# A change to a kernel

A Trainium2 kernel in Tile. Each change is traced through the code before it is run; then its result is given, and at the end why.

## The inputs

From the reference program:

~~~python
D_MODEL = 2048
BATCH = 1
SEQ = 256
DEPTH = 2
N_HEADS = 8
HEAD_DIM = 128
ATTN_W = N_HEADS * HEAD_DIM
CONV_CH = D_MODEL // 2
CONV_K = 31
FFN_HIDDEN = ((8 * D_MODEL // 3 + 255) // 256) * 256
PLE_DIM = 256
Q_BLOCK = 128
EPS = 1e-6
IN_COLS = 2 * CONV_CH + 3 * ATTN_W + N_HEADS + 2 * D_MODEL
NEG_INF = -1e30
kernel_name = "hybrid_conformer_fox_gated_trunk"
_drawn_inputs = setup_inputs
def setup_inputs(seed: int = 0) -> dict:
    key = jax.random.key(seed)
    ks = jax.random.split(key, 20)
    f32 = jnp.float32
    def w(k, shape, fan_in):
        return jax.random.normal(k, shape, f32) * (fan_in ** -0.5)
    def gain(k, shape):
        return 1.0 + 0.02 * jax.random.normal(k, shape, f32)
    return {
        "x": jax.random.normal(ks[0], (BATCH, SEQ, D_MODEL), f32),
        "p": jax.random.normal(ks[1], (DEPTH, BATCH, SEQ, PLE_DIM), f32),
        "norm_mix_g": gain(ks[2], (DEPTH, D_MODEL)),
        "w_in": w(ks[3], (DEPTH, D_MODEL, IN_COLS), D_MODEL),
        "b_forget": 2.0 + 0.1 * jax.random.normal(ks[4], (DEPTH, N_HEADS), f32),
        "conv_w": w(ks[5], (DEPTH, CONV_K, CONV_CH), CONV_K),
        "conv_b": 0.02 * jax.random.normal(ks[6], (DEPTH, CONV_CH), f32),
        "conv_ln_g": gain(ks[7], (DEPTH, CONV_CH)),
        "conv_ln_b": 0.02 * jax.random.normal(ks[8], (DEPTH, CONV_CH), f32),
        "w_conv_out": w(ks[9], (DEPTH, CONV_CH, D_MODEL), CONV_CH),
        "w_attn_out": w(ks[10], (DEPTH, ATTN_W, D_MODEL), ATTN_W),
        "w_out": w(ks[11], (DEPTH, D_MODEL, D_MODEL), D_MODEL),
        "norm_ffn_g": gain(ks[12], (DEPTH, D_MODEL)),
        "w_gate_up": w(ks[13], (DEPTH, D_MODEL, 2 * FFN_HIDDEN), D_MODEL),
        "w_down": w(ks[14], (DEPTH, FFN_HIDDEN, D_MODEL), FFN_HIDDEN),
        "norm_ple_g": gain(ks[15], (DEPTH, D_MODEL)),
        "w_ple_gate": w(ks[16], (DEPTH, D_MODEL, D_MODEL), D_MODEL),
        "w_ple_proj": w(ks[17], (DEPTH, PLE_DIM, D_MODEL), PLE_DIM),
        "final_g": gain(ks[18], (D_MODEL,)),
    }
def setup_inputs(seed=0):
    import zlib
    import numpy as np
    out = dict(_drawn_inputs(seed))
    spreads = {}
    factors = {'norm_mix_g': 4.308,
     'b_forget': 3.949,
     'conv_b': 3.081,
     'conv_ln_g': 5.787,
     'conv_ln_b': 6.8,
     'norm_ffn_g': 3.315,
     'norm_ple_g': 8.0,
     'final_g': 2.844}
    for name, (base, spread) in spreads.items():
        noise = np.random.default_rng([zlib.crc32(name.encode()), seed]).standard_normal(out[name].shape)
        drawn = base * np.exp(spread * noise) if base else spread * noise
        out[name] = __import__('jax').numpy.asarray(drawn.astype(out[name].dtype))
    for name, factor in factors.items():
        out[name] = (out[name] * factor).astype(out[name].dtype)
    return out
~~~

## The kernel

This version passes the check below.

~~~python
import math
from collections import deque
from contextlib import ExitStack
import concourse.bass as bass
import concourse.tile as tile
from concourse import mybir
from concourse._compat import with_exitstack
from concourse.masks import make_identity
F32 = mybir.dt.float32
F32R = mybir.dt.float32r
AF = mybir.ActivationFunctionType
ALU = mybir.AluOpType
AX = mybir.AxisListType
P = 128
D = 2048
S = 256
L = 2
H = 8
HD = 128
CH = 1024
CK = 31
FF = 5632
EPS = 1e-6
NEG = -1e30
KD = D // P
KC = CH // P
N4 = D // 512
NV = 3 * KD + KC * CK + 3 * KC
FFN_PARTS = (3, 4, 4)
PAIRS = 28
WARM = 10
RAWS = 8
FAST = (2, 1)
CONV = 7
PAUSE = 2 * CONV, lambda: None
GLU, VALUE, KEY, QUERY, GATE_A, GATE_B = (0, 2), (4, 5), (6, 8), (7, 9), 10, 14
@with_exitstack
def trunk(ctx, tc, xT, xR, pT, wI, wF, wC, wA, wOut, wGU, wD, wPG, wPP, vec, bF, gF, out):
    nc = tc.nc
    pool = lambda name, bufs, **kw: ctx.enter_context(tc.tile_pool(name=name, bufs=bufs, **kw))
    const = pool("const", 1)
    pairs = pool("pairs", PAIRS)
    raws = pool("raws", RAWS)
    whs = pool("whs", 5)
    wls = pool("wls", 5)
    tmps = pool("tmps", 4)
    keep = pool("keep", 2)
    pmm = pool("pmm", 2, space=bass.MemoryType.PSUM)
    pms = pool("pms", 4, space=bass.MemoryType.PSUM)
    act, dve, pe = nc.scalar, nc.vector, nc.tensor
    uid = iter(range(1 << 30))
    def pair(dtype=F32):
        return pairs.tile([P, 2, 512], dtype, tag="pair", name=f"pair{next(uid)}")
    def tmp():
        return tmps.tile([P, 512], F32, tag="tmp", name=f"tmp{next(uid)}")
    def small(n=2):
        return keep.tile([P, 16], F32, tag="small", name=f"small{next(uid)}", bufs=8)[:, :n]
    def bank_mm():
        return pmm.tile([P, 2, 512], F32, tag="mm", name=f"mm{next(uid)}")
    def bank_ms():
        return pms.tile([P, 512], F32, tag="ms", name=f"ms{next(uid)}")
    turns = deque()
    tasks = deque()
    background = deque()
    credit = [0]
    def run():
        for _ in range(len(turns)):
            turns.popleft()()
        if tasks:
            tasks.popleft()()
    def fill(n):
        credit[0] += n
        while background and credit[0] > 0:
            cost, op = background.popleft()
            credit[0] -= cost
            op()
        if not background:
            credit[0] = 0
    xt = const.tile([P, 2, D], F32, tag="xt", name="xt")
    vecs = const.tile([P, L * NV], F32, tag="vecs", name="vecs")
    bfs = const.tile([P, L, H], F32, tag="bfs", name="bfs")
    ident = const.tile([P, P], F32, tag="ident", name="ident")
    make_identity(nc, ident)
    ones = const.tile([P, P], F32, tag="ones", name="ones")
    nc.gpsimd.memset(ones, 1.0)
    inv_c = const.tile([P, 1], F32, tag="inv_c", name="inv_c")
    nc.gpsimd.memset(inv_c, 1.0 / CH)
    mean_c = const.tile([P, P], F32, tag="mean_c", name="mean_c")
    nc.gpsimd.memset(mean_c, 1.0 / CH)
    mhalf = const.tile([P, 2], F32, tag="mhalf", name="mhalf")
    nc.gpsimd.memset(mhalf, -0.5)
    upper = const.tile([P, S], F32, tag="upper", name="upper")
    nc.gpsimd.memset(upper, 1.0)
    nc.gpsimd.affine_select(
        out=upper[:, :P], in_=upper[:, :P], compare_op=ALU.is_ge, fill=0.0, base=0,
        pattern=[[1, P]], channel_multiplier=-1,
    )
    cmask = const.tile([P, S], F32, tag="cmask", name="cmask")
    nc.gpsimd.memset(cmask, 0.0)
    nc.gpsimd.affine_select(
        out=cmask[:, P:], in_=cmask[:, P:], compare_op=ALU.is_ge, fill=NEG, base=0,
        pattern=[[-1, P]], channel_multiplier=1,
    )
    nident = const.tile([P, P], F32R, tag="nident", name="nident")
    lf = const.tile([P, 2, P], F32, tag="lf", name="lf")
    nc.gpsimd.memset(lf, 0.0)
    def fetch(src):
        raw = raws.tile([P, 2, 512], F32, tag="raw", name=f"raw{next(uid)}")
        nc.sync.dma_start(raw.rearrange("p k n -> p (k n)"), src)
        return raw
    def split(raw):
        h = whs.tile([P, 2, 512], F32R, tag="wh", name=f"wh{next(uid)}")
        l = wls.tile([P, 2, 512], F32R, tag="wl", name=f"wl{next(uid)}")
        act.activation(h, raw, AF.Copy)
        dve.tensor_tensor(l, raw, h.bitcast(F32), op=ALU.subtract)
        recent[0] = h
        return h, l
    recent = [None]
    def fetch_first(src, hook):
        parts = []
        for half in range(2):
            raw = raws.tile([P, 2, 512], F32, tag="raw", name=f"raw{next(uid)}")
            h = whs.tile([P, 2, 512], F32R, tag="wh", name=f"wh{next(uid)}")
            l = wls.tile([P, 2, 512], F32R, tag="wl", name=f"wl{next(uid)}")
            c = half * 1024
            if half == 0:
                for k in range(2):
                    nc.scalar.dma_start(raw[:, k, :], src[:, k * 512 : (k + 1) * 512])
                warm()
                hook()
            else:
                nc.sync.dma_start(raw.rearrange("p k n -> p (k n)"), src[:, c : c + 1024])
            for k in range(2):
                act.activation(h[:, k, :], raw[:, k, :], AF.Copy)
                dve.tensor_tensor(l[:, k, :], raw[:, k, :], h[:, k, :].bitcast(F32), op=ALU.subtract)
            parts.append((h, l))
        return parts
    class Sum:
        def __init__(self, n, bank):
            self.n, self.left, self.bank = n, n, bank
        @property
        def t(self):
            return self.bank()
        def add(self, xh, xl, wh, wl):
            start = self.left == self.n
            self.left -= 1
            pe.matmul(self.t, lhsT=xh, rhs=wh, start=start, stop=False)
            pe.matmul(self.t, lhsT=xh, rhs=wl, start=False, stop=False)
            pe.matmul(self.t, lhsT=xl, rhs=wh, start=False, stop=self.left == 0)
    def once(make):
        made = []
        def get():
            if not made:
                made.append(make())
            return made[0]
        return get
    def sums_of_blocks(n1, n2=None):
        t = once(bank_mm)
        return t, Sum(n1, lambda: t()[:, 0, :]), Sum(n1 if n2 is None else n2, lambda: t()[:, 1, :])
    def plain(sums, xs, k0, parts, blocks=range(2)):
        h, l = parts
        for kk in range(2):
            for b in blocks:
                xh, xl = xs[k0 + kk]
                sums[b].add(xh(b), xl(b), h[:, kk, :], l[:, kk, :])
    def await_x(xs, ks):
        while not all(k in xs for k in ks):
            assert turns or tasks
            run()
    def chunk(groups, xs, hook=None):
        n = sum(len(ks) for _, ks in groups)
        if n == 2:
            sums = [Sum(n, once(bank_ms)) for _ in range(2)]
        else:
            t, *sums = sums_of_blocks(n)
        for src, ks in groups:
            if hook is not None:
                parts = fetch_first(src, hook)
                hook = None
            else:
                parts = [split(fetch(src[:, o * 512 : (o + 2) * 512])) for o in range(0, len(ks), 2)]
            await_x(xs, ks)
            for j, p in enumerate(parts):
                plain(sums, xs, ks[2 * j], p)
            run()
            fill(CONV)
        return t() if n > 2 else [b.t for b in sums]
    def fast_chunks(fast, w1, w2, xs, ks, first, by_block=None):
        nf, nk = 2 * len(fast), 4 * len(ks)
        p1, q5, q6, q7 = (Sum(nf, once(bank_ms)) for _ in range(4))
        c1, c11, c12 = sums_of_blocks(nf + nk)
        c2, c21, c22 = sums_of_blocks(nf + nk, nk)
        left = deque()
        for w, sums in ((w1, (c11, c12)), (w2, (c21, c22))):
            for g, k0 in enumerate(ks):
                for half in range(2):
                    left.append((w[len(fast) + g][:, half * 1024 : (half + 1) * 1024], sums, k0 + 2 * half))
        state = dict(quiet=True)
        def go(n=1):
            for _ in range(n):
                src, sums, k0 = left.popleft()
                parts = split(fetch(src))
                await_x(xs, (k0, k0 + 1))
                plain(sums, xs, k0, parts)
                fill(CONV // 2 + len(left) % 2)
                if not state["quiet"]:
                    run()
        def product(to, operand, raw):
            h, l = split(raw)
            xh, xl = operand
            for kk in range(2):
                to.add(xh(kk), xl(kk), h[:, kk, :], l[:, kk, :])
        add = lambda o, a, b: dve.tensor_tensor(o, a, b, op=ALU.add)
        sub = lambda o, a, b: dve.tensor_tensor(o, a, b, op=ALU.subtract)
        u1, u2 = pair(), pair()
        for g, f in enumerate(fast):
            a11, sm = fetch(w1[g][:, :1024]), fetch(w2[g][:, :1024])
            nc.gpsimd.dma_start(sm.rearrange("p k n -> p (k n)"), w1[g][:, :1024], accum_op=ALU.add)
            a22, a12 = fetch(w2[g][:, 1024:]), fetch(w1[g][:, 1024:])
            product(p1, f(B11), a11)
            product(c21, f(N4X), a22)
            go()
            product(c11, f(B21), a12)
            if len(left) > 2 * len(ks):
                go()
            product(q7, f(T3), sm)
            add(sm, sm, a22)
            product(q6, f(T2), sm)
            sub(a11, sm, a11)
            product(q5, f(M1), a11)
            add(a12, a12, sm)
            product(c12, f(B22), a12)
        act.activation(u1[:, 0, :], p1.t, AF.Copy)
        sub(u1[:, 1, :], u1[:, 0, :], q6.t)
        add(u2[:, 0, :], u1[:, 1, :], q7.t)
        add(u1[:, 1, :], u1[:, 1, :], q5.t)
        add(u2[:, 1, :], u2[:, 0, :], q5.t)
        state["quiet"] = False
        go(len(left) - 2 * len(ks))
        add(u1, u1, c1())
        first(u1)
        if by_block is None:
            go(len(left))
            sub(u2, c2(), u2)
            return u2
        go(len(left) - 4)
        held = [(split(fetch(src)), k0) for src, _, k0 in left]
        for b, c in enumerate((c21, c22)):
            for parts, k0 in held:
                plain([c, c], xs, k0, parts, [b])
            sub(u2[:, b, :], c.t, u2[:, b, :])
            by_block(b, u2)
    def by_four(w, n=N4):
        return [(w[g], range(4 * g, 4 * g + 4)) for g in range(n)]
    def halves(o, src, scale=None):
        hi, lo = o[..., :S], o[..., S:]
        if scale is None:
            act.activation(hi, src, AF.Copy)
            dve.tensor_tensor(lo, src, hi.bitcast(F32), op=ALU.subtract)
        else:
            act.activation(hi, src, AF.Copy, scale=scale)
            dve.scalar_tensor_tensor(lo, src, scale, hi.bitcast(F32), op0=ALU.mult, op1=ALU.subtract)
    def turned(src):
        for half in range(2):
            pt = bank_ms()
            for kk in range(2):
                for b in range(2):
                    c = (2 * half + kk) * P
                    pe.transpose(pt[:, kk * S + b * P : kk * S + (b + 1) * P], src(b)[:, c : c + P], ident)
            yield half, pt.rearrange("p (k s) -> p k s", k=2)
    def by_blocks(o):
        return (lambda b: o[:, b * P : (b + 1) * P]), (lambda b: o[:, S + b * P : S + (b + 1) * P])
    B11, B12, B21, B22, M1, T2, T3, N4X = range(8)
    class Fast:
        def __init__(self):
            self.f = [pair().rearrange("p a (n k s) -> p (a n) k s", n=2, k=2) for _ in range(2)]
        def take(self, half, pt, gains=None):
            src = pt.rearrange("p k (b s) -> p b k s", b=2)
            to = self.f[0][:, 2 * half : 2 * half + 2]
            if gains is None:
                act.activation(to, src, AF.Copy)
            else:
                for kk in range(2):
                    act.activation(to[:, :, kk, :], src[:, :, kk, :], AF.Copy, scale=gains[kk])
            if half == 1:
                self.make()
        def make(self):
            f = lambda n: self.f[n // 4][:, n % 4]
            sub = lambda o, a, b, op: dve.tensor_tensor(f(o), f(a), f(b), op=op)
            sub(M1, B11, B12, ALU.subtract)
            sub(T2, M1, B22, ALU.add)
            sub(T3, B22, B12, ALU.subtract)
            sub(N4X, B21, T2, ALU.subtract)
            self.h, self.l = [], []
            for t in self.f:
                h, l = (pair(F32R).rearrange("p a b -> p (a b)") for _ in range(2))
                t = t.rearrange("p n k s -> p (n k s)")
                act.activation(h, t, AF.Copy)
                dve.tensor_tensor(l, t, h.bitcast(F32), op=ALU.subtract)
                self.h.append(h.rearrange("p (n k s) -> p n k s", n=4, k=2))
                self.l.append(l.rearrange("p (n k s) -> p n k s", n=4, k=2))
            self.f = None
        def __call__(self, which):
            h, l = self.h[which // 4][:, which % 4], self.l[which // 4][:, which % 4]
            return (lambda kk: h[:, kk, :]), (lambda kk: l[:, kk, :])
        def column_tiles(self):
            for k in range(4):
                j, kk = divmod(k, 2)
                yield (
                    lambda b, j=j, kk=kk: self.h[0][:, 2 * j + b, kk, :],
                    lambda b, j=j, kk=kk: self.l[0][:, 2 * j + b, kk, :],
                )
        def both(self):
            for k in range(4):
                j, kk = divmod(k, 2)
                yield self.h[0][:, 2 * j : 2 * j + 2, kk, :], self.l[0][:, 2 * j : 2 * j + 2, kk, :]
    def operand(xs, k0, src, fast=None):
        for half, pt in turned(src):
            if fast is not None:
                fast.take(half, pt)
                continue
            o = pair(F32R)
            halves(o, pt)
            for kk in range(2):
                xs[k0 + 2 * half + kk] = by_blocks(o[:, kk, :])
        if fast is not None:
            xs.update(zip(range(k0, k0 + 4), fast.column_tiles()))
    class Norm:
        def __init__(self, gcol, fast=0):
            self.gcol, self.xs, self.tiles = gcol, {}, {}
            self.fast = [Fast() for _ in range(fast)]
            self.ss = small(8)
        def gain(self, k):
            return vecs[:, self.gcol + k : self.gcol + k + 1]
        def squares(self, n, blocks=range(2)):
            for b in blocks:
                act.activation(
                    tmp(), xt[:, b, n * 512 : (n + 1) * 512], AF.Square,
                    accum_out=self.ss[:, b * 4 + n : b * 4 + n + 1],
                )
        def turn(self, n):
            for half, pt in turned(lambda b: xt[:, b, n * 512 : (n + 1) * 512]):
                if n < len(self.fast):
                    self.fast[n].take(half, pt, [self.gain(4 * n + 2 * half + kk) for kk in range(2)])
                    if half == 1:
                        self.xs.update(zip(range(4 * n, 4 * n + 4), self.fast[n].column_tiles()))
                    continue
                o = pair(F32R)
                for kk in range(2):
                    k = 4 * n + 2 * half + kk
                    halves(o[:, kk, :], pt[:, kk, :], self.gain(k))
                    self.tiles[k] = o[:, kk, :]
                    self.xs[k] = by_blocks(self.tiles[k])
        def finish(self, blocks=2, b=0):
            if b == 0:
                self.rt = keep.tile([P, 2], F32, tag="rt", name=f"rt{next(uid)}", bufs=3)
            ms = small(blocks)
            ss = self.ss[:, 4 * b : 4 * (b + blocks)]
            dve.tensor_reduce(ms, ss.rearrange("p (b n) -> p b n", b=blocks), axis=AX.X, op=ALU.add)
            dve.tensor_scalar(ms, ms, 1.0 / D, EPS, op0=ALU.mult, op1=ALU.add)
            nc.gpsimd.tensor_tensor(self.rt[:, b : b + blocks], ms, mhalf[:, :blocks], op=ALU.pow)
        def r(self, b):
            return self.rt[:, b : b + 1]
    def advance(norm, n):
        norm.squares(n)
        turns.append(lambda: norm.turn(n))
        if n == N4 - 1:
            norm.finish()
    def rstd_c(q):
        ps = [bank_ms() for _ in range(2)]
        ms = small()
        for b in range(2):
            pe.matmul(ps[b][:, :1], lhsT=q[:, b * P : (b + 1) * P], rhs=inv_c, start=True, stop=True)
        for b in range(2):
            dve.tensor_scalar(ms[:, b : b + 1], ps[b][:, :1], EPS, None, op0=ALU.add)
        rt = small()
        nc.gpsimd.tensor_tensor(rt, ms, mhalf, op=ALU.pow)
        ps2 = bank_ms()
        dg = tmp()
        dve.tensor_scalar(dg[:, :P], ident, rt[:, 0:1], None, op0=ALU.mult)
        act.activation(dg[:, P:S], ident, AF.Copy, scale=rt[:, 1:2])
        pe.matmul(ps2[:, :S], lhsT=ones, rhs=dg[:, :S], start=True, stop=True)
        rb = keep.tile([P, S], F32, tag="lsum", name=f"rb{next(uid)}", bufs=1)
        act.activation(rb, ps2[:, :S], AF.Copy)
        return rb
    norm = Norm(0)
    xin = [pair() for _ in range(4)]
    def load_x(q, lo=0, hi=4):
        nc.sync.dma_start(
            xin[q].rearrange("p a b -> p (a b)")[:, lo * S : hi * S],
            xT[:, 4 * q + lo : 4 * q + hi, :].rearrange("p k s -> p (k s)"),
        )
    def take(q, lo=0, hi=4):
        for k in range(lo, hi):
            if k % 2 == 0:
                o = pair(F32R)
                norm.tiles[4 * q + k], norm.tiles[4 * q + k + 1] = o[:, 0, :], o[:, 1, :]
            norm.xs[4 * q + k] = by_blocks(norm.tiles[4 * q + k])
            halves(
                norm.tiles[4 * q + k], xin[q].rearrange("p a b -> p (a b)")[:, k * S : (k + 1) * S],
                norm.gain(4 * q + k),
            )
    load_x(0, 0, 2)
    nc.sync.dma_start(vecs[:, :KD], vec[:, :KD])
    def warm():
        act.activation(small(), ones[:, :2], AF.Copy)
        t = bank_ms()
        for _ in range(WARM):
            pe.matmul(t[:, :P], lhsT=ones, rhs=ones, start=True, stop=True)
    def hook():
        load_x(0, 2, 4)
        take(0)
    def early():
        norm.fast = [Fast()]
        for j in range(2):
            norm.fast[0].take(
                j, xin[0][:, j, :].rearrange("p (k s) -> p k s", k=2), [norm.gain(2 * j + kk) for kk in range(2)]
            )
        norm.xs.update(enumerate(norm.fast[0].column_tiles()))
    def rest(q):
        def go():
            take(q)
            load_x(q + 1) if q < 3 else None
            turns.append(rest(q + 1) if q < 3 else lambda: late(0))
        return go
    def late(b):
        if b < 2:
            act.activation(xt[:, b, :1], recent[0][:, 0, :1], AF.Copy)
            nc.sync.dma_start(xt[:, b, :], xR[:, b, :])
            turns.append(lambda: late(b + 1))
            return
        nc.sync.dma_start(vecs[:, KD:], vec[:, KD:])
        nc.sync.dma_start(bfs, bF.rearrange("l h -> (l h)").partition_broadcast(P))
        for n in range(N4):
            norm.squares(n)
        norm.finish()
        turns.append(early)
    for i in range(L):
        base = i * NV
        g_ffn, g_ple, c_w = base + KD, base + 2 * KD, base + 3 * KD
        c_b = c_w + KC * CK
        c_lg, c_lb = c_b + KC, c_b + 2 * KC
        col = lambda n: vecs[:, n : n + 1]
        def project(c, hook=None):
            return chunk(by_four(wI[i, c]), norm.xs, hook)
        u, cv = [], []
        def conv_ops(cs):
            for j in range(CK):
                for c in cs:
                    def op(c=c, j=j):
                        w = col(c_w + c * CK + j)
                        if j == 0:
                            dve.tensor_scalar(
                                cv[c], u[c][:, :S], w, col(c_b + c), op0=ALU.mult, op1=ALU.add
                            )
                        else:
                            dve.scalar_tensor_tensor(
                                cv[c], u[c][:, j : j + S], w, cv[c], op0=ALU.mult, op1=ALU.add,
                            )
                    yield 1, op
        def conv_in(hh, us):
            for half, pt in turned(lambda b: us[:, b, :]):
                for kk in range(2):
                    c = len(u)
                    uc = pairs.tile([P, 2, 512], F32, tag="pair", name=f"pair{next(uid)}") if c % 3 == 0 else None
                    if uc is not None:
                        conv_in.tile = uc.rearrange("p a b -> p (a b)")
                    uc = conv_in.tile[:, (c % 3) * 320 : (c % 3) * 320 + CK - 1 + S]
                    nc.gpsimd.memset(uc[:, : CK - 1], 0.0)
                    act.activation(uc[:, CK - 1 :], pt[:, kk, :], AF.Copy)
                    u.append(uc)
                    if c % 4 == 0:
                        conv_in.out = pair()
                    cv.append(conv_in.out[:, (c % 4) // 2, (c % 2) * S : (c % 2 + 1) * S])
                c = len(u)
                background.extend(conv_ops([c - 2, c - 1]))
        for hh in range(2):
            first = i == 0 and hh == 0
            if first:
                turns.append(lambda: (load_x(1), turns.append(rest(1))))
            pa = project(GLU[hh], hook if first else None)
            at, gt = pair(), pair()
            act.activation(at, pa, AF.Copy)
            pg = project(GLU[hh] + 1)
            for b in range(2):
                act.activation(gt[:, b, :], pg[:, b, :], AF.Sigmoid, scale=norm.r(b))
                dve.scalar_tensor_tensor(
                    at[:, b, :], at[:, b, :], norm.r(b), gt[:, b, :], op0=ALU.mult, op1=ALU.mult
                )
            turns.append(lambda hh=hh, at=at: conv_in(hh, at))
        wf = tmps.tile([P, KD, H], F32, tag="tmp", name=f"wf{next(uid)}")
        nc.sync.dma_start(wf, wF[i].rearrange("p (k h) -> p k h", h=H))
        wfc = tmps.tile([P, KD, 2, H], F32R, tag="tmp", name=f"wfc{next(uid)}")
        act.activation(wfc[:, :, 0, :], wf, AF.Copy)
        dve.tensor_tensor(wfc[:, :, 1, :], wf, wfc[:, :, 0, :].bitcast(F32), op=ALU.subtract)
        fls = tmp()
        chs = keep.tile([P, 512], F32R, tag="chs", name=f"chs{next(uid)}", bufs=1)
        ct = keep.tile([P, 16], F32, tag="ct", name=f"ct{next(uid)}", bufs=1)
        def logits():
            pf = bank_ms()
            lhsT = lambda k: wfc[:, k].rearrange("p a h -> p (a h)")
            for k in range(4, KD):
                pe.matmul(pf[:16, :], lhsT=lhsT(k), rhs=norm.tiles[k], start=(k == 4), stop=False)
            for k, (hi, lo) in enumerate(norm.fast[0].both()):
                pe.matmul(pf[:16, :S], lhsT=lhsT(k), rhs=hi, start=False, stop=False)
                pe.matmul(pf[:16, S:], lhsT=lhsT(k), rhs=lo, start=False, stop=(k == 3))
            act.activation(fls[:16, :], pf[:16, :], AF.Copy)
        def log_forget():
            pf = bank_ms()
            for b in range(2):
                for n in range(2):
                    c = b * 32 + n * 16
                    pe.transpose(
                        pf[:, c : c + 16], fls[:16, n * S + b * P : n * S + (b + 1) * P], ident[:16, :16]
                    )
            fl = small(16)
            dve.tensor_reduce(
                fl.rearrange("p (b h) -> p b h", h=H),
                pf[:, :64].rearrange("p (b m h) -> p b h m", b=2, h=H), axis=AX.X, op=ALU.add,
            )
            for b in range(2):
                dve.scalar_tensor_tensor(
                    fl[:, b * H : (b + 1) * H], fl[:, b * H : (b + 1) * H], norm.r(b), bfs[:, i, :],
                    op0=ALU.mult, op1=ALU.add,
                )
            ab = small(16)
            dve.tensor_scalar(ab, fl, -1.0, None, op0=ALU.mult)
            dve.tensor_tensor(ab, ab, fl, op=ALU.min)
            e = small(16)
            act.activation(e, ab, AF.Exp)
            z = small(16)
            dve.tensor_scalar(z, e, 2.0, None, op0=ALU.add)
            dve.reciprocal(z, z)
            dve.tensor_tensor(z, z, e, op=ALU.mult)
            z2 = small(16)
            dve.tensor_tensor(z2, z, z, op=ALU.mult)
            s = small(16)
            dve.tensor_scalar(s, z2, 1.0 / 17, 1.0 / 15, op0=ALU.mult, op1=ALU.add)
            for m in range(13, 0, -2):
                dve.tensor_tensor(s, s, z2, op=ALU.mult)
                dve.tensor_scalar(s, s, 1.0 / m, None, op0=ALU.add)
            dve.tensor_tensor(s, s, z, op=ALU.mult)
            dve.tensor_scalar(fl, fl, 0.0, None, op0=ALU.min)
            for b in range(2):
                sl = slice(b * H, (b + 1) * H)
                dve.scalar_tensor_tensor(lf[:, b, :H], s[:, sl], -2.0, fl[:, sl], op0=ALU.mult, op1=ALU.add)
        def running_sums():
            pc = bank_ms()
            pe.matmul(pc[:, :S], lhsT=lf[:, 0, :], rhs=upper, start=True, stop=False)
            pe.matmul(pc[:, P:S], lhsT=lf[:, 1, :], rhs=upper[:, :P], start=False, stop=True)
            halves(chs, pc[:, :S])
            pt0 = bank_ms()
            pe.matmul(pt0[:, :H], lhsT=upper[:, :P], rhs=lf[:, 0, :H], start=True, stop=True)
            act.activation(ct[:, :H], pt0[:, :H], AF.Copy)
            pt1 = bank_ms()
            pe.matmul(pt1[:, :H], lhsT=upper[:, P:], rhs=lf[:, 0, :H], start=True, stop=False)
            pe.matmul(pt1[:, :H], lhsT=upper[:, :P], rhs=lf[:, 1, :H], start=False, stop=True)
            act.activation(ct[:, H:], pt1[:, :H], AF.Copy)
        tasks.extend([logits, log_forget, lambda: None, running_sums])
        v = []
        for gq in range(2):
            pv_ = project(VALUE[gq])
            t = pair()
            for b in range(2):
                act.activation(t[:, b, :], pv_[:, b, :], AF.Copy, scale=norm.r(b))
            v.append(t)
        if i == 0:
            act.activation(nident, ident, AF.Copy, scale=-1.0)
        rq = keep.tile([P, 2], F32, tag="rq", name=f"rq{next(uid)}", bufs=1)
        dve.tensor_scalar(rq, norm.rt, 1.0 / math.sqrt(HD), None, op0=ALU.mult)
        kT, qT = {}, {}
        o_att = {}
        o_pairs = {}
        def by_column(c, to, h0, r):
            pp = project(c)
            t = pair()
            for b in range(2):
                act.activation(t[:, b, :], pp[:, b, :], AF.Copy, scale=r[:, b : b + 1])
            def turn():
                for half, pt in turned(lambda b: t[:, b, :]):
                    if half == 0:
                        turn.o = pair()
                    act.activation(turn.o[:, half, :], pt.rearrange("p k s -> p (k s)"), AF.Copy)
                    for kk in range(2):
                        to[h0 + 2 * half + kk] = turn.o[:, half, kk * S : (kk + 1) * S]
            turns.append(turn)
        def scores(hd):
            st = {}
            def sc():
                q, kt = qT[hd], kT[hd]
                st["p"] = tmp()
                for b in range(2):
                    n = (b + 1) * P
                    ps = bank_ms()
                    pe.matmul(ps[:, :n], lhsT=q[:, b * P : n], rhs=kt[:, :n], start=True, stop=False)
                    row = nident[:, hd : hd + 1].to_broadcast([P, P])
                    pe.matmul(ps[:, :n], lhsT=row, rhs=chs[:, S : S + n], start=False, stop=False)
                    pe.matmul(ps[:, :n], lhsT=row, rhs=chs[:, :n], start=False, stop=True)
                    t = st["p"][:, b * P : b * P + n]
                    dve.scalar_tensor_tensor(
                        t, ps[:, :n], ct[:, b * H + hd : b * H + hd + 1],
                        cmask[:, S - n :], op0=ALU.add, op1=ALU.add,
                    )
                    nm = small(3)
                    dve.tensor_reduce(nm[:, 0:1], t, axis=AX.X, op=ALU.max, negate=True)
                    act.activation(t, t, AF.Exp, bias=nm[:, 0:1], accum_out=nm[:, 1:2])
                    dve.reciprocal(nm[:, 2:3], nm[:, 1:2])
                    dve.tensor_scalar(t, t, nm[:, 2:3], None, op0=ALU.mult)
            def tr():
                pr = st["p"]
                pt = bank_ms()
                for n in range(3):
                    pe.transpose(pt[:, n * P : (n + 1) * P], pr[:, n * P : (n + 1) * P], ident)
                tt = tmp()
                act.activation(tt[:, : S + P], pt[:, : S + P], AF.Copy)
                st["t"] = tt
            def pv():
                tt = st["t"]
                po = bank_ms()
                vh = v[hd // 4]
                hs = slice((hd % 4) * HD, (hd % 4 + 1) * HD)
                pe.matmul(po[:, :S], lhsT=vh[:, 0, hs], rhs=tt[:, :S], start=True, stop=False)
                pe.matmul(po[:, P:S], lhsT=vh[:, 1, hs], rhs=tt[:, S : S + P], start=False, stop=True)
                if hd % 2 == 0:
                    o_pairs[hd // 2] = pair(F32R)
                o = o_pairs[hd // 2][:, hd % 2, :]
                halves(o, po[:, :S])
                o_att[hd] = by_blocks(o)
            return sc, tr, pv
        def attend(h0):
            heads = [scores(h0 + n) for n in range(4)]
            for n in range(4 + 2):
                if n >= 2:
                    tasks.append(heads[n - 2][2])
                if 1 <= n <= 4:
                    tasks.append(heads[n - 1][1])
                if n < 4:
                    tasks.append(heads[n][0])
        for hh in range(2):
            by_column(KEY[hh], kT, 4 * hh, norm.rt)
            by_column(QUERY[hh], qT, 4 * hh, rq)
            turns.append(lambda hh=hh: attend(4 * hh))
        o_conv = {}
        def conv_norm():
            sm = tmp()
            yield 1, lambda: dve.tensor_tensor(sm[:, :S], cv[0], cv[1], op=ALU.add)
            for c in range(2, KC):
                yield 1, lambda c=c: dve.tensor_tensor(sm[:, :S], sm[:, :S], cv[c], op=ALU.add)
            yield PAUSE
            ps = bank_ms()
            sq = keep.tile([P, S], F32, tag="lsum", name=f"lsum{next(uid)}", bufs=1)
            def center(c):
                if c == 0:
                    pe.matmul(ps[:, :S], lhsT=mean_c, rhs=sm[:, :S], start=True, stop=True)
                dve.scalar_tensor_tensor(cv[c], ps[:, :S], -1.0, cv[c], op0=ALU.mult, op1=ALU.add)
                if c == 0:
                    act.activation(sq, cv[c], AF.Square)
                else:
                    t = tmp()[:, :S]
                    act.activation(t, cv[c], AF.Square)
                    dve.tensor_tensor(sq, sq, t, op=ALU.add)
            for c in range(KC):
                yield 2, lambda c=c: center(c)
            r = {}
            def stat():
                r["rb"] = rstd_c(sq)
            yield PAUSE
            yield 6, stat
            def finish(c):
                t = cv[c]
                dve.tensor_tensor(t, t, r["rb"], op=ALU.mult)
                z = tmp()[:, :S]
                act.activation(z, t, AF.Sigmoid, scale=col(c_lg + c), bias=col(c_lb + c))
                dve.tensor_scalar(t, t, col(c_lg + c), col(c_lb + c), op0=ALU.mult, op1=ALU.add)
                dve.tensor_tensor(t, t, z, op=ALU.mult)
                if c % 2 == 0:
                    r["o"] = pair(F32R)
                o = r["o"][:, c % 2, :]
                halves(o, t)
                o_conv[c] = by_blocks(o)
            for c in range(KC):
                yield 4, lambda c=c: finish(c)
        def lazy(gen):
            it = gen()
            def step():
                f = next(it, None)
                if f is not None:
                    credit[0] -= f[0]
                    f[1]()
                    background.appendleft((0, step))
            return 0, step
        background.append(lazy(conv_norm))
        def sigmoids(c):
            ts = []
            def gate(t):
                for b in range(2):
                    act.activation(t[:, b, :], t[:, b, :], AF.Sigmoid, scale=norm.r(b))
                ts.append(t)
            gate(fast_chunks(norm.fast, wI[i, c], wI[i, c + 1], norm.xs, (4, 8, 12), gate))
            return ts
        def gated_by(t, pp):
            dve.tensor_tensor(t, t, pp, op=ALU.mult)
        y_att = sigmoids(GATE_B) + sigmoids(GATE_B + 2)
        while tasks:
            run()
        for n in range(N4):
            gated_by(y_att[n], chunk(by_four(wA[i, n], 2), o_att))
        merged = {}
        fast_merged = Fast()
        for n in range(N4):
            if n % 2 == 0:
                gate_a = sigmoids(GATE_A + n)
            if n == 0:
                while background:
                    fill(9)
            t = gate_a[n % 2]
            gated_by(t, chunk(by_four(wC[i, n], 2), o_conv))
            dve.tensor_tensor(t, t, y_att[n], op=ALU.add)
            turns.append(
                lambda n=n, t=t: operand(merged, 4 * n, lambda b: t[:, b, :], fast_merged if n == 0 else None)
            )
        def residual(n, acc):
            xc = xt[:, :, n * 512 : (n + 1) * 512]
            dve.tensor_tensor(xc, xc, acc, op=ALU.add)
        norm = Norm(g_ffn, fast=max(FAST))
        def onto_x(norm, n):
            def go(y):
                residual(n, y)
                if norm is not None:
                    advance(norm, n)
            return go
        for n in range(0, N4, 2):
            onto_x(norm, n + 1)(
                fast_chunks([fast_merged], wOut[i, n], wOut[i, n + 1], merged, (4, 8, 12), onto_x(norm, n))
            )
        after = Norm(g_ple, fast=1)
        c0 = 0
        for part, nch in enumerate(FFN_PARTS):
            hid = {}
            fast_hid = Fast()
            for c in range(c0, c0 + nch):
                w1, w2 = wGU[i, 2 * c], wGU[i, 2 * c + 1]
                o = pair() if c == 0 else None
                def gate(g):
                    nonlocal o
                    if o is None:
                        o = g
                    for b in range(2):
                        act.activation(o[:, b, :], g[:, b, :], AF.Silu, scale=norm.r(b))
                if c == 0:
                    gate(chunk(by_four(w1), norm.xs))
                    up = chunk(by_four(w2), norm.xs)
                else:
                    nf = FAST[c % len(FAST)]
                    up = fast_chunks(norm.fast[:nf], w1, w2, norm.xs, range(4 * nf, KD, 4), gate)
                for b in range(2):
                    dve.scalar_tensor_tensor(
                        o[:, b, :], up[:, b, :], norm.r(b), o[:, b, :], op0=ALU.mult, op1=ALU.mult
                    )
                turns.append(
                    lambda c=c, o=o, hid=hid, fast=fast_hid if c == c0 else None:
                    operand(hid, 4 * c, lambda b: o[:, b, :], fast)
                )
            for n in range(0, N4, 2):
                await_x(hid, (4 * c0,))
                on = after if part == len(FFN_PARTS) - 1 else None
                onto_x(on, n + 1)(
                    fast_chunks(
                        [fast_hid], wD[i, n][c0 : c0 + nch], wD[i, n + 1][c0 : c0 + nch], hid,
                        range(4 * c0 + 4, 4 * c0 + 4 * nch, 4), onto_x(on, n),
                    )
                )
            c0 += nch
            if part == len(FFN_PARTS) - 2:
                pin = tmp().rearrange("p (k s) -> p k s", k=2)
                nc.sync.dma_start(pin, pT[i])
                po = pair(F32R)
                halves(po, pin)
                ps = {k: by_blocks(po[:, k, :]) for k in range(2)}
        norm = after
        last = i == L - 1
        if last:
            gb = [pair().rearrange("p a b -> p (a b)") for _ in range(2)]
            for n in range(2):
                nc.sync.dma_start(gb[n], gF[n * 1024 : (n + 1) * 1024].partition_broadcast(P))
        after = Norm(0 if last else (i + 1) * NV, fast=int(not last))
        e = []
        def embed(n, y, blocks):
            xc = xt[:, blocks, n * 512 : (n + 1) * 512]
            for b in range(2)[blocks]:
                act.activation(y[:, b, :], y[:, b, :], AF.Sigmoid, scale=norm.r(b))
            y = y[:, blocks, :]
            dve.tensor_tensor(y, y, e[n][:, blocks, :], op=ALU.mult)
            dve.tensor_tensor(xc, xc, y, op=ALU.add)
            for b in range(2)[blocks]:
                if last:
                    after.squares(n, [b])
                    if n == N4 - 1:
                        after.finish(1, b)
                    xb = xt[:, b, n * 512 : (n + 1) * 512]
                    dve.tensor_tensor(xb, xb, gb[n // 2][:, (n % 2) * 512 : (n % 2 + 1) * 512], op=ALU.mult)
        def embedded(n):
            def go(y):
                embed(n, y, slice(0, 2))
                if not last:
                    advance(after, n)
            return go
        def end(b, y):
            embed(N4 - 1, y, slice(b, b + 1))
            for o in range(0, D, 512):
                xc = xt[:, b, o : o + 512]
                if o % 1024 == 0:
                    dve.tensor_scalar(xc, xc, after.r(b), None, op0=ALU.mult)
                    nc.sync.dma_start(out[:, b, o : o + 512], xc)
                else:
                    act.activation(xc, xc, AF.Copy, scale=after.r(b))
                    nc.scalar.dma_start(out[:, b, o : o + 512], xc)
        for n in range(0, N4, 2):
            for m in range(2):
                e.append(pair())
                for b, t in enumerate(chunk([(wPP[i, n + m], range(2))], ps)):
                    act.activation(e[n + m][:, b, :], t, AF.Copy)
            ending = last and n == N4 - 2
            y = fast_chunks(
                norm.fast, wPG[i, n], wPG[i, n + 1], norm.xs, (4, 8, 12), embedded(n),
                by_block=end if ending else None,
            )
            if not ending:
                embedded(n + 1)(y)
        norm = after
def kernel(**inputs):
    import numpy as np
    import concourse.bacc as bacc
    from concourse.bass_utils import run_bass_kernel_spmd
    a = {k: np.asarray(v) for k, v in inputs.items()}
    def chunks(w):
        kk, n = w.shape
        return w.reshape(kk // 512, 4, P, n // 512, 512).transpose(3, 0, 2, 1, 4).reshape(n // 512, kk // 512, P, 2048)
    def cols(v):
        return v.reshape(-1, P).T
    wI, wF, wC, wA, wOut, wGU, wD, wPG, wPP, vec = ([] for _ in range(10))
    for i in range(L):
        w = a["w_in"][i]
        c = lambda lo: chunks(w[:, lo : lo + 512])[0]
        wI.append(np.stack(
            [c(lo) for lo in (0, 1024, 512, 1536, 4096, 4608, 3072, 2048, 3584, 2560)]
            + [c(5128 + 512 * n) for n in range(8)]
        ))
        wF.append(w[:, 5120:5128].reshape(KD, P, H).transpose(1, 0, 2).reshape(P, KD * H))
        wC.append(chunks(a["w_conv_out"][i]))
        wA.append(chunks(a["w_attn_out"][i]))
        wOut.append(chunks(a["w_out"][i]))
        gu = chunks(a["w_gate_up"][i])
        wGU.append(np.stack([gu[: FF // 512], gu[FF // 512 :]], 1).reshape(gu.shape))
        wD.append(chunks(a["w_down"][i]))
        wPG.append(chunks(a["w_ple_gate"][i]))
        wPP.append(a["w_ple_proj"][i].reshape(2, P, N4, 512).transpose(2, 1, 0, 3).reshape(N4, P, 1024))
        vec += [cols(a["norm_mix_g"][i]), cols(a["norm_ffn_g"][i]), cols(a["norm_ple_g"][i])]
        vec.append(a["conv_w"][i].reshape(CK, KC, P).transpose(2, 1, 0).reshape(P, KC * CK))
        vec += [cols(a["conv_b"][i]), cols(a["conv_ln_g"][i]), cols(a["conv_ln_b"][i])]
    x = a["x"].reshape(S, D)
    arrays = {
        "xT": x.reshape(S, KD, P).transpose(2, 1, 0),
        "xR": x.reshape(2, P, D).transpose(1, 0, 2),
        "pT": a["p"].reshape(L, S, 2, P).transpose(0, 3, 2, 1),
        "wI": np.stack(wI), "wF": np.stack(wF), "wC": np.stack(wC), "wA": np.stack(wA),
        "wOut": np.stack(wOut), "wGU": np.stack(wGU), "wD": np.stack(wD),
        "wPG": np.stack(wPG), "wPP": np.stack(wPP),
        "vec": np.concatenate(vec, 1), "bF": a["b_forget"], "gF": a["final_g"],
    }
    arrays = {f"in_{k}_dram": np.ascontiguousarray(v) for k, v in arrays.items()}
    nc = bacc.Bacc("TRN2", target_bir_lowering=False, num_devices=1, dynamic_dma_scratch_size=4096)
    args = [
        nc.dram_tensor(k, v.shape, mybir.dt.from_np(v.dtype), kind="ExternalInput").ap()
        for k, v in arrays.items()
    ]
    args.append(nc.dram_tensor("out_0_dram", (P, 2, D), F32, kind="ExternalOutput").ap())
    with tile.TileContext(nc) as tc:
        trunk(tc, *args)
    r = run_bass_kernel_spmd(nc, [arrays], core_ids=[0])
    got = r.results[0]["out_0_dram"]
    return np.ascontiguousarray(got.transpose(1, 0, 2).reshape(1, S, D))
~~~

## The check

Each version is built for the chip and then run in the instruction-level simulator with its race detector on. The run must end, and the outputs must be finite and agree with the reference within bounds. A version can fail by a data race, a semaphore race, a deadlock, NaN or inf, wrong values, a read of memory that it has not written, or a refusal by the build. The simulator fills memory that was never written with NaN and refuses most reads of bytes that still belong to an earlier tile. Tile gives a tile its slot at its first write; tiles of one tag take their slots in the order in which the code first writes them, while other ready work may be reordered; a deadlock over slots is found when the kernel is built.

## Change 1, to the kernel above

~~~diff
--- before.py
+++ after.py
@@ -273,9 +273,11 @@
     B11, B12, B21, B22, M1, T2, T3, N4X = range(8)
     class Fast:
         def __init__(self):
-            self.f = [pair().rearrange("p a (n k s) -> p (a n) k s", n=2, k=2) for _ in range(2)]
+            self.f = None
         def take(self, half, pt, gains=None):
             src = pt.rearrange("p k (b s) -> p b k s", b=2)
+            if half == 0:
+                self.f = [pair().rearrange("p a (n k s) -> p (a n) k s", n=2, k=2) for _ in range(2)]
             to = self.f[0][:, 2 * half : 2 * half + 2]
             if gains is None:
                 act.activation(to, src, AF.Copy)
@@ -411,12 +413,14 @@
         load_x(0, 2, 4)
         take(0)
     def early():
-        norm.fast = [Fast()]
-        for j in range(2):
-            norm.fast[0].take(
-                j, xin[0][:, j, :].rearrange("p (k s) -> p k s", k=2), [norm.gain(2 * j + kk) for kk in range(2)]
-            )
-        norm.xs.update(enumerate(norm.fast[0].column_tiles()))
+        norm.fast = [Fast() for _ in range(2)]
+        for q, f in enumerate(norm.fast):
+            for j in range(2):
+                f.take(
+                    j, xin[q][:, j, :].rearrange("p (k s) -> p k s", k=2),
+                    [norm.gain(4 * q + 2 * j + kk) for kk in range(2)],
+                )
+            norm.xs.update(zip(range(4 * q, 4 * q + 4), f.column_tiles()))
     def rest(q):
         def go():
             take(q)
@@ -499,11 +503,11 @@
         def logits():
             pf = bank_ms()
             lhsT = lambda k: wfc[:, k].rearrange("p a h -> p (a h)")
-            for k in range(4, KD):
-                pe.matmul(pf[:16, :], lhsT=lhsT(k), rhs=norm.tiles[k], start=(k == 4), stop=False)
-            for k, (hi, lo) in enumerate(norm.fast[0].both()):
+            for k in range(8, KD):
+                pe.matmul(pf[:16, :], lhsT=lhsT(k), rhs=norm.tiles[k], start=(k == 8), stop=False)
+            for k, (hi, lo) in enumerate(part for f in norm.fast for part in f.both()):
                 pe.matmul(pf[:16, :S], lhsT=lhsT(k), rhs=hi, start=False, stop=False)
-                pe.matmul(pf[:16, S:], lhsT=lhsT(k), rhs=lo, start=False, stop=(k == 3))
+                pe.matmul(pf[:16, S:], lhsT=lhsT(k), rhs=lo, start=False, stop=(k == 7))
             act.activation(fls[:16, :], pf[:16, :], AF.Copy)
         def log_forget():
             pf = bank_ms()
@@ -690,26 +694,26 @@
                     background.appendleft((0, step))
             return 0, step
         background.append(lazy(conv_norm))
-        def sigmoids(c):
+        def sigmoids(c, nf):
             ts = []
             def gate(t):
                 for b in range(2):
                     act.activation(t[:, b, :], t[:, b, :], AF.Sigmoid, scale=norm.r(b))
                 ts.append(t)
-            gate(fast_chunks(norm.fast, wI[i, c], wI[i, c + 1], norm.xs, (4, 8, 12), gate))
+            gate(fast_chunks(norm.fast[:nf], wI[i, c], wI[i, c + 1], norm.xs, range(4 * nf, KD, 4), gate))
             return ts
         def gated_by(t, pp):
             dve.tensor_tensor(t, t, pp, op=ALU.mult)
-        y_att = sigmoids(GATE_B) + sigmoids(GATE_B + 2)
+        y_att = sigmoids(GATE_B, 1) + sigmoids(GATE_B + 2, 1)
         while tasks:
             run()
         for n in range(N4):
             gated_by(y_att[n], chunk(by_four(wA[i, n], 2), o_att))
         merged = {}
-        fast_merged = Fast()
+        fast_merged = {0: Fast(), 3: Fast()}
         for n in range(N4):
             if n % 2 == 0:
-                gate_a = sigmoids(GATE_A + n)
+                gate_a = sigmoids(GATE_A + n, 2)
             if n == 0:
                 while background:
                     fill(9)
@@ -717,7 +721,7 @@
             gated_by(t, chunk(by_four(wC[i, n], 2), o_conv))
             dve.tensor_tensor(t, t, y_att[n], op=ALU.add)
             turns.append(
-                lambda n=n, t=t: operand(merged, 4 * n, lambda b: t[:, b, :], fast_merged if n == 0 else None)
+                lambda n=n, t=t: operand(merged, 4 * n, lambda b: t[:, b, :], fast_merged.get(n))
             )
         def residual(n, acc):
             xc = xt[:, :, n * 512 : (n + 1) * 512]
@@ -730,8 +734,12 @@
                     advance(norm, n)
             return go
         for n in range(0, N4, 2):
+            by = (0, 1, 2, 3) if n == 0 else (0, 3, 1, 2)
             onto_x(norm, n + 1)(
-                fast_chunks([fast_merged], wOut[i, n], wOut[i, n + 1], merged, (4, 8, 12), onto_x(norm, n))
+                fast_chunks(
+                    [fast_merged[g] for g in by[: 1 + n // 2]], *([wOut[i, m][g] for g in by] for m in (n, n + 1)),
+                    merged, [4 * g for g in by[1 + n // 2 :]], onto_x(norm, n),
+                )
             )
         after = Norm(g_ple, fast=1)
         c0 = 0
@@ -783,7 +791,7 @@
             gb = [pair().rearrange("p a b -> p (a b)") for _ in range(2)]
             for n in range(2):
                 nc.sync.dma_start(gb[n], gF[n * 1024 : (n + 1) * 1024].partition_broadcast(P))
-        after = Norm(0 if last else (i + 1) * NV, fast=int(not last))
+        after = Norm(0 if last else (i + 1) * NV, fast=0 if last else 2)
         e = []
         def embed(n, y, blocks):
             xc = xt[:, blocks, n * 512 : (n + 1) * 512]
~~~

### Trace

1. The hunks in order.
 - `Fast`: the two `f` pairs (tag "pair", 28 slots) are named at `take(half == 0)`, no longer in `__init__`.
 - `early`: two `Fast` objects from `xin[0]` and `xin[1]`; `norm.xs[0..7]` replaced.
 - `logits`: tiles 8..15, then eight parts of two `Fast`; flags at k == 8 and k == 7.
 - `sigmoids(c, nf)`: GATE_B with nf = 1, GATE_A with nf = 2.
 - `fast_merged`: a dict for n = 0 and n = 3; `.get(n)` in the turn.
 - wOut: groups reordered by `by`, one fast group and then two.
 - Next layer's `Norm`: fast = 2.

2. Can `f` be read before it is made? `take(0)` makes the list and writes slots 0,1 of `f[0]`; `take(1)` writes slots 2,3 and calls `make`, which writes M1, T2, T3, N4X into `f[1]` and then h and l. Every caller (`early`, `operand`, `turn`) takes half 0 before half 1. Since a slot is bound at first write, moving the `tile()` call alters nothing about slots. Closed.

3. Does `early` read live and correct data? `load_x(1)` fills `xin[1]` with k = 4..7 at 256 columns each, so `xin[1][:, j, :]` holds k = 4+2j and 5+2j; the gains are `4*q + 2*j + kk`, the same k. `early` runs at the run() of group 2 of the second GLU project: pa's runs do load_x(1), rest(1) with rest(2), rest(3), late(0); pg's do late(1), late(2), early. Group 3 then uses only xs[12..15], untouched. `xin[1]` has its last read here, so it simply keeps its slot longer.

4. `logits` by hand. k = 8 writes `pf[:16, :]` whole with start=True, k = 9..15 add; then parts 0..3 from fast[0] and 4..7 from fast[1], with `lhsT(k)` for the same k. hi adds into columns 0..255 and lo into 256..511, and the last carries stop. One start covers the bank before anything adds, as the Trainium skill's PSUM page requires. `norm.tiles[8..15]` exists in layer 0 through `take(2)`, `take(3)` and in layer 1 through `turn(2)`, `turn(3)`, since only n < 2 goes to Fast. By VALUE both Fasts are made.

5. `fast_chunks` with nf = 2, ks = 8, 12: left = 8. Loop g = 0: go, then 7 > 4, go; g = 1: go (5 left), 5 > 4, go (4 left). All four w1 items are consumed. c11 expects 4 + 8 = 12 adds: two B21 products of 2, four plains of 2. c12 likewise 12. c21 expects 12: 4 from N4X, 8 from w2. c22 expects 8. p1, q5, q6, q7 expect 4 each, two per group. `go(len(left) - 4)` is go(0), then `c1()` is read complete. Counts agree.

6. Does background work take "ms" banks during the nf = 2 quiet loop of GATE_A? `fill` runs inside `go`, and p1, q5, q6, q7 may hold all four banks in g = 1. Costs: 248 convolution + 7 adds + 14 + 16 + 14 + 6 + 32 = 337. Credits before GATE_A: 32 groups × 7 = 224, two GATE_B at 42 = 84, eight wA groups × 7 = 56, together 364. The background is empty beforehand, so nothing asks for a bank there. GATE_B keeps nf = 1 and its old timing.

7. Can `await_x` in a quiet loop run a turn? In GATE_A all xs exist. In wOut n = 0 the quiet goes want merged 4..7, whose turn ran in the second GATE_A; merged 8..11 came in the n = 3 chunk; merged 12..15 come at the first non-quiet run, before the go that needs them. For n = 2, ks 4 and 8 exist and fast_merged[3] is made. No turn enters a quiet loop.

8. Index check in wOut. n = 0: by = (0,1,2,3), fast [0], ks [4,8,12], weight list unpermuted. n = 2: by = (0,3,1,2), fast [0,3], weights g0, g3, g1, g2, ks [4,8]; `w[len(fast) + g]` gives g1 for k 4 and g2 for k 8. Each reordered list element is a [P, 2048] view, so `[:, :1024]` is legal, and the accumulating DMA reads the same g as the fetch before it. The row sets pair up.

9. Pair slots. The norm now holds 4 + 4 + 4 = 12 pairs through attention, two more than before. Is 28 exceeded?
 - `early`: xin 2, tiles 4, at 1, Fasts at most 4 + 6: 17.
 - GATE_B first run: norm 12, u 1 (only c = 6,7 unfinished), cv 2, v 2, K/Q 3 plus the new one, t 1, o_pairs 1, u1/u2 2: 25.
 - GATE_B second: norm 12, cv 2, v 1, K/Q 2, o_pairs 4, y 4: 25.
 - wA: norm 12, cv 2, o_pairs 4, y 4, o_conv 4: 26.
 - n = 1 chunk, making fast_merged[0]: norm 12, y 3, o_conv 4, gate_a 1 or 2, f and halves 5 or 6: at most 27 or so, within 28.
 - Second GATE_A after its products: both norm Fasts are dead, leaving 4; the total falls below 20.
 - wOut: merged 4 + 2 + 2 + 4 = 12, u1/u2 2, next norm's first Fast 6: 20.
 - PLE of layer 0: norm 10, next Fasts 4 + 6, e 2, po 1: 23.
 No point asks for a 29th slot, so no allocation waits on a later instruction.

10. Layer 1's `Norm(fast=2)`: `turn(0)` runs in the n = 0 goes and `turn(1)` in the next wPP chunk, where chunk holds two "ms" banks and `turned` one or two, which leaves room. The last norm keeps fast = 0 and is never turned. GATE_B's `norm.fast[:1]` with ks 4, 8, 12 reads xs[4..7] from `column_tiles` of fast[1], the raw blocks B11..B22 split, which are the plain x values.

11. Values: the added fast groups are the same seven-product identity that the gate-up path already runs with two groups; more subtraction adds a little rounding, with operands still split into high and low halves. The bound is not printed, so slight doubt remains.

12. Weighing. Nothing followed to a failure. The riskiest new demand is the pair pool while fast_merged[0] is made beside twelve norm pairs, closed by the last readers listed in step 9; next are the "ms" banks, closed by 364 credits against 337. The forecast is that it passes.

Verdict before the run: it passes the check (chance of passing: 85 in 100).

### Result

The version passed the check. It also gave the right result on a Trainium2 chip.

## Why change 1 passed

A near version deadlocked:

~~~text
DeadlockException: Deadlock detected!
Tile ms860_4644 (needed by I-4645, InstMatmult from kernel.py::269) is waiting for a slot of tag 'ms' of pool 'pms' (bufs=4); all of that tag's slots are held by ms825_4498, ms840_4567, ms843_4579, ms846_4591.
Tile wh897_4838 (needed by I-4840, InstActivation from kernel.py::114) is waiting for a slot of tag 'wh' of pool 'whs' (bufs=5); all of that tag's slots are held by wh858_4640, wh864_4672, wh867_4684, wh875_4733, wh894_4820.
[cut]
~~~

From that version to this one:

~~~diff
--- before.py
+++ after.py
@@ -711,5 +711,5 @@
             gated_by(y_att[n], chunk(by_four(wA[i, n], 2), o_att))
         merged = {}
-        fast_merged = [Fast() for _ in range(2)]
+        fast_merged = {0: Fast(), 3: Fast()}
         for n in range(N4):
             if n % 2 == 0:
@@ -722,5 +722,5 @@
             dve.tensor_tensor(t, t, y_att[n], op=ALU.add)
             turns.append(
-                lambda n=n, t=t: operand(merged, 4 * n, lambda b: t[:, b, :], fast_merged[n] if n < 2 else None)
+                lambda n=n, t=t: operand(merged, 4 * n, lambda b: t[:, b, :], fast_merged.get(n))
             )
         def residual(n, acc):
@@ -735,6 +735,10 @@
             return go
         for n in range(0, N4, 2):
+            by = (0, 1, 2, 3) if n == 0 else (0, 3, 1, 2)
             onto_x(norm, n + 1)(
-                fast_chunks(fast_merged, wOut[i, n], wOut[i, n + 1], merged, (8, 12), onto_x(norm, n))
+                fast_chunks(
+                    [fast_merged[g] for g in by[: 1 + n // 2]], *([wOut[i, m][g] for g in by] for m in (n, n + 1)),
+                    merged, [4 * g for g in by[1 + n // 2 :]], onto_x(norm, n),
+                )
             )
         after = Norm(g_ple, fast=1)
~~~

The weak spot is `await_x` inside the quiet part of `fast_chunks`. From the first fast group's product into q5 on, p1, q7, q6 and q5 own all four "ms" slots until the reads after the loop (`act.activation(u1[:, 0, :], p1.t, AF.Copy)`, the subtraction of q6 and the additions of q7 and q5).

In the near version wOut n = 0 had fast groups 0 and 1 and ks (8, 12). Its third quiet `go` had k0 = 12. The turn for n = 3 was queued after the last wC chunk and had not run, so `await_x` called `run()`, and `turned` asked for a fifth "ms" bank. The message fits: ms860 is wanted by a matmul (line 269 is `pe.transpose` in `turned`, counting back from the diff hunk that starts at line 273), and four "ms" tiles hold the tag. wh858 and ms860 have adjoining numbers, as `split` precedes `await_x`; that weight slot stays held because its products wait for the turn.

This version uses `by[: 1 + n // 2]`. At n = 0 there is one fast group and ks are 4, 8, 12, so the two quiet goes want 4 and 6, already made. The first loud `go` (k0 = 8) is followed by `run()`, which makes group 3, after reads of all four banks have been written. At n = 2 groups 0 and 3 are fast and everything exists. The rule is the stated slot rule plus the code's `bufs` count.

The trace in hindsight. Step 7 decided it: it asks whether `await_x` in a quiet loop can run a turn, and closes it with the right k values. Step 6 supplies the other half, that p1, q5, q6, q7 may hold all four banks; its 337 and 364 recount correctly. Step 9 is partly an estimate ("at most 27 or so"; its listed maxima add to 27), and step 12 ranks the pair pool first, though the near version broke on "ms". The pass settles the slot doubt and, with the chip result, the rounding doubt of step 11.

To carry over. When a change moves a group of operands into a loop that holds every slot of a tag, list which operands are not yet made there, and check that waiting for one cannot run code that needs another slot of that tag.
